# A change to a kernel

A Trainium2 kernel in raw Bass. Each change is traced through the code before it is run; then its result is given, and at the end why.

## The inputs

From the reference program:

~~~python
D_MODEL = 1024
BATCH = 1
SEQ = 256
DEPTH = 1
HEAD_DIM = 64
N_HEADS_MOBA = 8
N_HEADS_SB = 8
D_MOBA = N_HEADS_MOBA * HEAD_DIM
D_SB = N_HEADS_SB * HEAD_DIM
MOBA_BLOCK = 256
MOBA_TOP_K = 3
Q_CHUNK = 128
ROPE_THETA = 500000.0
ROPE_DIM = HEAD_DIM // 4
D_FF = 2816
FFN_RES = 0.5
EPS = 1e-6
D_IN = 3 * D_MOBA + 3 * D_SB + 2 * D_MODEL
NEG = -1e30
DEPTH_2 = 2
CHUNK = 64
N_MEM = 256
A_GROUPS = 4
A_GROUP_DIM = 128
A_WIDTH = A_GROUPS * A_GROUP_DIM
A_BLOCK = 128
FOX_HEADS = 8
FOX_HEAD_DIM = 64
FOX_WIDTH = FOX_HEADS * FOX_HEAD_DIM
Q_BLOCK = 128
POOL_WINDOWS = (2, 4, 8, 16)
POOL_GROUP_DIM = 128
POOL_WIDTH = len(POOL_WINDOWS) * POOL_GROUP_DIM
CONV_WIDTH = 512
CONV_K = 3
MIX_WIDTH = 1024
EVEN_IN = 2 * A_WIDTH + 3 * FOX_WIDTH + FOX_HEADS
ODD_IN = POOL_WIDTH + 3 * CONV_WIDTH
XA_HEADS = 4
XA_HEAD_DIM = 128
XA_WIDTH = XA_HEADS * XA_HEAD_DIM
D_FF_2 = -(-(8 * D_MODEL) // (3 * 256)) * 256
N_EVEN = (DEPTH_2 + 1) // 2
N_ODD = DEPTH_2 // 2
def setup_inputs(seed=0):
    out = dict(first_inputs(seed))
    for name, value in second_inputs(seed + 1).items():
        if name != "x":
            out[name + "_2"] = value
    return out
def setup_inputs(seed=0):
    import zlib
    import numpy as np
    out = dict(_drawn_inputs(seed))
    spreads = {}
    factors = {'b_gate': 8.0,
     'g_xa_2': 8.0,
     'g_mem_2': 5.558,
     'xa_gq_2': 8.0,
     'xa_gk_2': 8.0,
     'e_g_qn_2': 5.912,
     'e_g_kn_2': 5.207,
     'o_s_pool_2': 2.95}
    for name, (base, spread) in spreads.items():
        noise = np.random.default_rng([zlib.crc32(name.encode()), seed]).standard_normal(out[name].shape)
        drawn = base * np.exp(spread * noise) if base else spread * noise
        out[name] = __import__('jax').numpy.asarray(drawn.astype(out[name].dtype))
    for name, factor in factors.items():
        out[name] = (out[name] * factor).astype(out[name].dtype)
    return out
~~~

## The kernel

This version passes the check below. Parts that the changes do not touch are left out, as marked.

~~~python
from contextlib import ExitStack
import numpy as np
import concourse.bass as bass
from concourse import mybir
from concourse.alu_op_type import AluOpType as ALU
F32 = mybir.dt.float32
F32R = mybir.dt.float32r
I32 = mybir.dt.int32
U16 = mybir.dt.uint16
ACT = mybir.ActivationFunctionType
AX = mybir.AxisListType
P = 128
T = 256
NT = T // P
D = 1024
KT = D // P
# ... lines 17 to 21 left out
ROPE_HALF = 8
POOL_WINDOWS = (2, 4, 8, 16)
# ... lines 24 to 30 stand in the diff
          ("xq0", 4), ("xo0", 4), ("ffn2", 66), ("o_in", 16), ("o_out", 8), ("xq1", 4), ("xo1", 4), ("ffn3", 66)]
FIRST = {}
TOTAL = 0
for _name, _count in STREAM:
    FIRST[_name] = TOTAL
# ... lines 36 to 43 left out
    BEFORE.append(max([v for v in range(_u) if SLOT[v] == _s], default=None))
ROWS = [("ffn1_norm", 8), ("mix_norm", 8), ("ffn2_norm", 8), ("g_mix_2", 16), ("g_xa_2", 16),
        ("g_mem_2", 16), ("g_ffn_2", 16), ("o_s_pool_2", 4), ("o_conv_w_2", 12), ("e_b_s_2", 4),
        ("xa_gq_2", 2), ("xa_gk_2", 2), ("e_g_qn_2", 1), ("e_g_kn_2", 1)]
COL = {}
NCOL = 0
for _name, _count in ROWS:
    COL[_name] = NCOL
# ... lines 52 to 65 left out
SILU_SET = 18
def shape_constants():
    idx = np.arange(P)
    ident = np.eye(P, dtype=np.float32)
# ... lines 70 to 95 left out
def two_block_kernel(nc, d, out):
    ctx = ExitStack()
    with ctx:
        def sb(name, shape, dt=F32):
            return ctx.enter_context(nc.sbuf_tensor("sb_" + name, shape, dt))
        def sem(name):
            return ctx.enter_context(nc.semaphore(name))
# ... lines 103 to 106 left out
        aTh = sb("aTh", [P, KT, T], F32R)
        aTl = sb("aTl", [P, KT, T], F32R)
# ... lines 109 to 118 left out
        scores = sb("scores", [P, 2, 384])
        probs = sb("probs", [P, 4, 512])
# ... lines 121 to 123 left out
        ident = sb("ident", [P, P])
        tri = sb("tri", [P, P])
# ... lines 126 to 134 stand in the diff
        wf_hl_flat = sb("wf_hl", [P, 16 * (KT - 1) + P], F32R)
        wf_hl = wf_hl_flat[:, 0:16 * KT].rearrange("p (k c) -> p k c", k=KT)
        fT = sb("fT", [16, T])
        ssq = sb("ssq", [P, 24])
# ... lines 139 to 157 left out
        turn_p = sb("turn_p", [P, NT, ROPE_HALF])
# ... lines 159 to 161 left out
        gf = gates[:, :, :].rearrange("p t c -> p (t c)")
# ... lines 163 to 165 left out
        for t, m in ((0, 2), (0, 4), (1, 2)):
            raws.append(z[:, t, m:m + 2, :].rearrange("p m c -> p (m c)"))
        mem_x = gf[:, 0:NT * D].rearrange("p (t c) -> p t c", t=NT)
        kTm = [gf[:, D * l:D * l + D].rearrange("p (h t) -> p h t", h=4) for l in range(2)]
# ... lines 170 to 176 stand in the diff
        planesT = probs[:, 3, :].bitcast(U16)
        hT = probsT[:, 0, :].rearrange("p (k t) -> p k t", k=2)
# ... lines 179 to 192 left out
        bank = [ctx.enter_context(nc.psum_tensor(f"bank{i}", [P, 512], F32)) for i in range(8)]
# ... lines 194 to 202 left out
        FFN_FIRST_BANK = [2, 4, 2, 2]
# ... lines 204 to 208 left out
        AFTER_OUT = (2, 4, 5, 7, 8)
        loaded = [sem(f"loaded{i}") for i in range(NFFN)]
# ... lines 211 to 217 stand in the diff
        x_ready = sem("x_ready")
        x_pre = sem("x_pre")
        xt_psum = sem("xt_psum")
        a_high = sem("a_high")
        a_low = sem("a_low")
        ssq_done = sem("ssq_done")
# ... lines 224 to 230 left out
        planes_turned = sem("planes_turned")
# ... lines 232 to 247 stand in the diff
        cos_arg = sem("cos_arg")
        rope_tab = sem("rope_tab")
        rope_done = sem("rope_done")
# ... lines 251 to 258 stand in the diff
        wf_high = sem("wf_high")
# ... lines 260 to 289 left out
        ya_high = sem("ya_high")
# ... lines 291 to 298 stand in the diff
        memv_evac_d = sem("memv_evac_d")
# ... lines 300 to 335 left out
        xa_at = HeadSems("xa", cross=True)
# ... lines 337 to 343 stand in the diff
        QT_BANKS = [6, 6, 4, 4]
# ... lines 345 to 349 left out
        xv = d["x"][0].rearrange("(t p) c -> p t c", p=P)
        block = ctx.enter_context(nc.Block())
        @block.sync
        def _(sp):
# ... lines 354 to 357 left out
            def free_raw(u, c=0):
                if not isinstance(c, int):
                    sp.wait_ge(low_done, u - NFFN + 1 + 6 * c)
                    return
                u += 6 * c
                if BEFORE[u] is not None:
                    sp.wait_ge(low_done, BEFORE[u] + 1)
                if u in Z_FREE:
                    sp.wait_ge(units_used, Z_FREE[u])
# ... lines 367 to 374 left out
            def load_quarters(u, w):
                for i, (kq, h) in enumerate(QUARTERS):
                    free_raw(u + i)
                    for j in range(2):
                        dst = raws[SLOT[u + i]][:, 512 * j:512 * j + 512].rearrange("p (k n) -> p k n", k=2)
                        k0 = 4 * kq + 2 * j
                        sp.dma_start(dst, w[:, k0:k0 + 2, 256 * h:256 * h + 256]).then_inc(loaded[SLOT[u + i]], 16)
# ... lines 382 to 393 left out
            def load_ffn(f):
                u = FIRST[f"ffn{f}"]
                for i in range(4):
                    if f == 0 and i == 0:
# ... lines 398 to 411 stand in the diff
                    load_down(u + 64 + k, f, 2 * (NFC - 1) + k)
            def load_first_unit():
                for k in range(2):
# ... lines 415 to 421 stand in the diff
            for m, n0 in enumerate(W_IN_COLS):
                load_chunk(FIRST["w_in"] + 4 * m, w_in, n0)
# ... lines 424 to 456 left out
            for n in range(2):
                for t in range(NT):
                    sp.wait_ge(x_ready, 32 + 2 * n + t + 1)
                    sp.dma_start(ov[:, t, 512 * n:512 * n + 512], x[:, t, 512 * n:512 * n + 512])\
                      .then_inc(stored, 16)
            sp.wait_ge(stored, 64)
        @block.gpsimd
        def _(pool):
            links = [0]
            def link(ins):
                links[0] += 1
                ins.then_inc(pool_chain, 1)
                pool.wait_ge(pool_chain, links[0])
            pool.memset(zeros[:].bitcast(F32), 0.0).then_inc(const_set, 1)
# ... lines 471 to 478 stand in the diff
                c = slice(2 * stat, 2 * stat + 2)
                link(pool.tensor_scalar(msq[:, c], ssq[:, c], 1.0 / D, EPS, ALU.mult, ALU.add))
                pool.tensor_tensor(rstd[:, c], msq[:, c], half_neg[:, 0:2], ALU.pow).then_inc(rstd_ready, 1)
            def head_rstd(n, slot, count, width, scaled=False):
                pool.wait_ge(hssq_done, n + 1)
                a, b = (1.0, width * EPS) if scaled else (1.0 / width, EPS)
# ... lines 485 to 501 stand in the diff
            link(pool.tensor_copy(pos_f[:], pos_i[:]))
            for t in range(NT):
                ins = pool.tensor_scalar(ang[:, t, :], invf[:], pos_f[:, t:t + 1], None, ALU.mult)
            link(ins)
            MAGIC = 1.5 * 2.0 ** 23
            for _ in range(2):
# ... lines 508 to 511 left out
                for part in two_pi_parts():
                    for n_part in (turn_h[:].bitcast(F32), turn_l[:]):
                        link(pool.tensor_scalar(turn_p[:], n_part, part, None, ALU.mult))
# ... lines 515 to 522 stand in the diff
                pool.dma_start(gates[:, 0, 512 * i:512 * i + 512], bass.AP(bg.tensor, bg.offset + 512 * i, [[0, P], [1, 512]]))\
                    .then_inc(bias_in, 16)
            pool.wait_ge(units_used, 54)
            pool.dma_start(tri[:], d["c_tri"]).then_inc(consts_in, 16)
# ... lines 527 to 535 stand in the diff
            token_rstd(2, 2)
# ... lines 537 to 542 stand in the diff
                pool.wait_ge(units_used, FIRST["ffn1"] + 36 + 6 * i)
                pool.dma_start(final_gain[:, 512 * i:512 * i + 512], bass.AP(fn.tensor, fn.offset + 512 * i, [[0, P], [1, 512]]))\
                    .then_inc(fin_in, 16)
            pool.wait_ge(units_used, FIRST["ffn1"] + 48)
            pool.dma_start(gvB, bass.AP(gv.tensor, gv.offset, [[0, P], [1, 512]])).then_inc(gv_in, 16)
            pool.dma_start(wf[:], kview(d["e_w_in_2"][0])[:, :, 2560:2568]).then_inc(small_in, 16)
# ... lines 549 to 555 left out
            pool.wait_ge(a_high, 8 * MEM1_FILL + 8)
            pool.wait_ge(a_low, 8 * MEM1_FILL + 8)
            pool.dma_start(band, d["c_band"]).then_inc(band_in, 16)
            pool.dma_start(wpool, d["o_w_pool_2"][0].rearrange("g c d -> c g d")).then_inc(band_in, 16)
# ... lines 560 to 570 left out
        def _(act):
            links = [0]
            def link(ins):
                links[0] += 1
                ins.then_inc(act_chain, 1)
                act.wait_ge(act_chain, links[0])
            def copy(dst, src, scale=1.0):
                return act.activation(dst, src, ACT.Copy, scale=scale)
            def split(u, c=0):
                u = u + LEAD
                if isinstance(c, int):
                    u, c = u + 6 * c, 0
                    if u >= TOTAL:
                        return
                act.wait_ge(loaded[SLOT[u]], 32 * NTH[u] + 32 * c)
                if u >= NSPLIT:
                    act.wait_ge(units_used, u - NSPLIT + 1 + 6 * c)
                copy(wh[:, u % NSPLIT, :], raws[SLOT[u]]).then_inc(high_done, 1)
            def splits(u, n):
                for i in range(n):
# ... lines 591 to 604 stand in the diff
            def token_ssq(stat, src):
                for t in range(NT):
                    junk_free()
                    squares[0] += 1
                    act.activation(junk[:], src[:, t, :], ACT.Square,
                                   accum_out=ssq[:, 2 * stat + t:2 * stat + t + 1]).then_inc(ssq_done, 1)
# ... lines 611 to 614 left out
            def load_tables(number):
                act.add_instruction(mybir.InstLoadActFuncSet(name=nc.get_next_instruction_name(), act_func_set_id=number))
            def ffn(f, tail=None):
# ... lines 618 to 622 left out
                def ht_step(n, dst):
                    act.wait_ge(ht_psum, 2 * f + n)
                    copy(dst, bank[6][:, :]).then_inc(ht_high, 1)
# ... lines 626 to 630 left out
                def turned_step(c):
                    act.wait_ge(hT_joined, (NFC - 2) * f + c)
                    copy(hTh[:, :, :], hT).then_inc(ht_high, 1)
                def turn_hidden():
                    act.dma_start_transpose(planesT.rearrange("p (b r) -> p b r", r=P), planes).then_inc(planes_turned, 16)
                def body(c, turned, tail_chunk=False):
# ... lines 637 to 641 left out
                    act.wait_ge(units_used, u + 8 + 6 * c)
# ... lines 643 to 651 left out
                if f > 0:
                    xt_high(norm, 0)
                    if f > 1:
# ... lines 655 to 662 stand in the diff
                silu_step(0, FFN_FIRST_BANK[f])
# ... lines 664 to 669 left out
                ht_step(2, aTh[:, 6:8, :])
# ... lines 671 to 697 stand in the diff
            split(u0)
            token_ssq(1, x)
            act.wait_ge(ang_ready, 1)
            act.activation(turn_p[:], ang[:], ACT.Abs).then_inc(cos_arg, 1)
# ... lines 702 to 709 stand in the diff
                act.wait_ge(at.qt_psum, 2 * k + 1)
                copy(qkT[:, k, 0:2, :], bank[QT_BANKS[k]][:, :], scale).then_inc(at.qt_evac_a, 1)
            def mix_high(m):
                act.wait_ge(units_used, u0 + 4 * m + 4)
                copy(z[:, 0, m, :], bank[W_IN_BANKS[m]][:, :], rs(1, 0)).then_inc(mix_evac_a, 1)
# ... lines 715 to 730 left out
            def stick_step(at, heads, i):
# ... lines 732 to 736 left out
                act.activation(probs[:, i % 4, 0:384], scores[:, i % 2, :], ACT.Exp).then_inc(at.sb_probs, 1)
            def pt_step(at, i, width, src=bank[6]):
# ... lines 739 to 741 left out
                copy(probsT[:, i % 2, 0:width], src[:, 0:width]).then_inc(at.pt_evac, 1)
# ... lines 743 to 794 left out
            def merged_high(half):
                for g in (2 * half, 2 * half + 1):
                    act.wait_ge(mgt_psum, g + 1)
                    copy(yTh[:, 2 * g:2 * g + 2, :], bank[MERGED_BANKS[g]][:, :]).then_inc(mgt_high, 1)
            merged_high(0)
            splits(FIRST["w_out"], 3)
# ... lines 801 to 811 stand in the diff
            mk, u0 = FIRST["mem_k0"], FIRST["e_in"]
            token_ssq(MEM_STAT, mem_x)
            act.wait_ge(x_pre, 4)
            token_ssq(FINAL_STAT, x)
            def evac(n_units, bank_, stat, dst, done, func=ACT.Copy, tiles=(0,)):
                act.wait_ge(units_used, n_units)
# ... lines 818 to 821 left out
            def head_squares(src, done, dst=junk[:]):
# ... lines 823 to 828 left out
                act.activation(dst.rearrange("p (t c) -> p t c", t=NT), src, ACT.Square).then_inc(sq_done, 1)
# ... lines 830 to 837 left out
            copy(wf_hl[:, :, 0:8], wf[:, :, :]).then_inc(wf_high, 1)
# ... lines 839 to 974 left out
        def _(dve):
            links = [0]
            def link(ins):
                links[0] += 1
                ins.then_inc(dve_chain, 1)
                dve.wait_ge(dve_chain, links[0])
            def rs(stat, t):
                return rstd[:, 2 * stat + t:2 * stat + t + 1]
            def split(u, c=0):
                u = u + LEAD
                if isinstance(c, int):
                    u, c = u + 6 * c, 0
                    if u >= TOTAL:
                        return
                dve.wait_ge(high_done, u + 1 + 6 * c)
                dve.tensor_tensor(wl[:, u % NSPLIT, :], raws[SLOT[u]],
                                  wh[:, u % NSPLIT, :].bitcast(F32), ALU.subtract).then_inc(low_done, 1)
            def splits(u, n):
                for i in range(n):
                    split(u + i)
            def xt_low_pair(norm, g):
                fill, col = NORM_FILL[norm]
                dve.wait_ge(a_high, 8 * fill + 2 * g + 2)
                for j in range(2):
                    k = 2 * g + j
                    dve.scalar_tensor_tensor(aTl[:, k, :], bank[6 + g % 2][:, T * j:T * j + T],
                                             vecs[:, col + k:col + k + 1], aTh[:, k, :].bitcast(F32),
                                             ALU.mult, ALU.subtract).then_inc(a_low, 1)
            def xt_low(norm, half):
                for g in (2 * half, 2 * half + 1):
                    xt_low_pair(norm, g)
            def hand_over(alpha, banks, ready, done, norm, last_units):
                left = list(last_units)
                def update(half, t, a, b):
                    c = slice(512 * half + a, 512 * half + b)
                    return dve.scalar_tensor_tensor(x[:, t, c], bank[banks[half] + t][:, a:b], alpha, x[:, t, c],
                                                    ALU.mult, ALU.add)
# ... lines 1012 to 1033 left out
            def ffn(f, done, norm_after, tail=None):
                u, norm = FIRST[f"ffn{f}"], FFN_NORM[f]
                def mul_step(c, first_bank=0):
                    for t in range(NT):
                        dve.wait_ge(silu_done, 2 * NFC * f + t + 1 + 2 * c)
                        dve.scalar_tensor_tensor(hid[:, t, :], bank[first_bank + t][:, FC:2 * FC], rs(norm, t),
                                                 silu[:, t, :], ALU.mult, ALU.mult).then_inc(h_ready, 1)
                def ht_step(c, low, high):
                    dve.wait_ge(ht_high, NFC * f + c + 1)
                    dve.tensor_tensor(low, bank[6][:, :], high.bitcast(F32), ALU.subtract).then_inc(ht_low, 1)
                def join_step(c):
                    dve.wait_ge(planes_turned, 16 * (NFC - 2) * f + 16 * c)
                    turned = planesT.rearrange("p (h t k r) -> p h k t r", h=2, t=NT, k=2)
                    for h in range(2):
                        ins = dve.tensor_copy(hT_halves[:, h], turned[:, h])
                    ins.then_inc(hT_joined, 1)
                def turned_step(c):
                    dve.wait_ge(ht_high, NFC * f + c + 1)
                    dve.tensor_tensor(hTl[:, :, :], hT, hTh[:, :, :].bitcast(F32), ALU.subtract).then_inc(ht_low, 1)
                def body(c, turned):
                    for i in range(2):
                        split(u + 4 + i, c)
                    if turned:
                        join_step(c)
                        turned_step(c)
                    for i in range(2, 4):
                        split(u + 4 + i, c)
                    mul_step(c + 1)
# ... lines 1062 to 1067 stand in the diff
                body(0, False)
                with dve.Fori(1, NFC - 2, 1) as c:
                    body(c, True)
                body(NFC - 2, True)
                ht_step(NFC - 1, aTl[:, 6:8, :], aTh[:, 6:8, :])
                if tail is not None:
                    tail()
# ... lines 1075 to 1097 stand in the diff
            def evac(n_units, bank_, stat, dst, done):
                dve.wait_ge(units_used, n_units)
                dve.tensor_scalar(dst[:, 1, :], bank[bank_ + 1][:, :], rs(stat, 1), None, ALU.mult).then_inc(done, 1)
# ... lines 1101 to 1126 left out
            def scores_step(at, heads, i):
# ... lines 1128 to 1130 left out
                if i >= 2:
                    before = heads[i - 2][0]
# ... lines 1133 to 1229 left out
            def merge(n):
                a, b = slice(512 * n, 512 * n + 512), slice(D + 512 * n, D + 512 * n + 512)
                dve.wait_ge(units_used, FIRST["branch_moba"] + 2 + 2 * n)
                for t in range(NT):
                    link(dve.tensor_tensor(gates[:, t, a], gates[:, t, a], bank[4 - 4 * n + t][:, :], ALU.mult))
                    dve.tensor_tensor(gates[:, t, a], gates[:, t, a], gates[:, t, b], ALU.add).then_inc(mg_ready, 1)
            def merged_low(half):
                for g in (2 * half, 2 * half + 1):
                    dve.wait_ge(mgt_high, g + 1)
                    dve.tensor_tensor(yTl[:, 2 * g:2 * g + 2, :], bank[MERGED_BANKS[g]][:, :],
                                      yTh[:, 2 * g:2 * g + 2, :].bitcast(F32), ALU.subtract).then_inc(mgt_low, 1)
# ... lines 1241 to 1245 left out
            splits(FIRST["w_out"], 2)
            merged_low(1)
# ... lines 1248 to 1257 stand in the diff
                    dve.scalar_tensor_tensor(yTl[:, k, :], memT[:, k, :], vecs[:, col:col + 1],
                                             yTh[:, k, :].bitcast(F32), ALU.mult, ALU.subtract).then_inc(m0_low, 1)
            ffn(1, x_pre, None, memory_low)
# ... lines 1261 to 1265 left out
            for half in range(2):
                c = slice(512 * half, 512 * half + 512)
                for t in range(NT):
                    dve.scalar_tensor_tensor(x[:, t, c], x[:, t, c], rs(FINAL_STAT, t), final_gain[:, c],
                                             ALU.mult, ALU.mult).then_inc(x_ready, 1)
            splits(mk + 1, 3)
            def head_sums(n, slot, heads, src=junk[:]):
                dve.wait_ge(sq_done, n + 1)
                dve.tensor_reduce(hssq[:, slot, 0:NT * heads], src.rearrange("p (h c) -> p h c", h=NT * heads),
                                  AX.X, ALU.add).then_inc(hssq_done, 1)
# ... lines 1276 to 1283 left out
            def km_low(l):
                dve.wait_ge(km_psum, 2 * l + 2)
                dve.tensor_scalar(kTm[l][:, 2:4, :], bank[7][:, :].rearrange("p (h t) -> p h t", h=2),
                                  vecs[:, COL["xa_gk_2"] + l:COL["xa_gk_2"] + l + 1], None, ALU.mult).then_inc(km_evac[1], 1)
# ... lines 1288 to 1291 left out
            dve.tensor_tensor(wf_hl[:, :, 8:16], wf[:, :, :], wf_hl[:, :, 0:8].bitcast(F32), ALU.subtract).then_inc(wf_low, 1)
# ... lines 1293 to 1472 left out
            for g in range(2):
                dve.wait_ge(gbt_psum, g + 1)
                dve.tensor_tensor(convT[:, 2 * g:2 * g + 2, :], convT[:, 2 * g:2 * g + 2, :],
                                  bank[6 + g][:, :].rearrange("p (b t) -> p b t", b=2), ALU.mult).then_inc(yd_ready, 1)
            for g in range(2):
                dve.wait_ge(yd_high, g + 1)
                dve.tensor_tensor(yTl[:, 4 + 2 * g:6 + 2 * g, :], convT[:, 2 * g:2 * g + 2, :],
                                  yTh[:, 4 + 2 * g:6 + 2 * g, :].bitcast(F32), ALU.subtract).then_inc(yd_low, 1)
# ... lines 1481 to 1485 left out
        def _(pe):
            def tok(t):
                return slice(P * t, P * t + P)
# ... lines 1489 to 1492 left out
            def square(u, k0, lh, ll, banks, start, stop, c=0, halfway=None):
# ... lines 1494 to 1501 left out
                ins.then_inc(units_used, 1)
            def first_unit():
                for k in range(2):
                    pe.wait_ge(first_high if k == 0 else high_done, 1)
                    pe.wait_ge(a_high, k + 1)
# ... lines 1507 to 1514 stand in the diff
                    pe.wait_ge(first_low if k == 0 else low_done, 1)
                    for t in range(NT):
                        ins = pe.matmul(bank[FFN_FIRST_BANK[0] + t][:, :], aTh[:, k, tok(t)], wl[:, 0, w], start=False, stop=False)
                ins.then_inc(units_used, 1)
            def chunk(u, banks, ready=None, lh=aTh, ll=aTl, before=None, begun=0):
                for i in range(begun, 4):
                    if before is not None and i in before:
                        before[i]()
                    second = None
                    if ready is not None:
                        sem_, n = ready
                        if i == 0:
                            pe.wait_ge(sem_, n + 1)
                            second = lambda: pe.wait_ge(sem_, n + 2)
                        else:
                            pe.wait_ge(sem_, n + 2 * i + 2)
                    square(u + i, 2 * i, lh, ll, banks, i == 0, i == 3, halfway=second)
            def transposes(dst, tiles):
                for j in range(2):
                    for t in range(NT):
                        ins = pe.transpose(dst[:, T * j + P * t:T * j + P * t + P], tiles(j, t), ident[:])
# ... lines 1536 to 1557 stand in the diff
                    for t in range(NT):
# ... lines 1559 to 1571 left out
                def down_unit(c, k, start=False):
# ... lines 1573 to 1575 left out
                            ins = down(u + 8 + k, k, n, t, start, False, hTh, hTl)
# ... lines 1577 to 1583 stand in the diff
                down_unit(0, 1)
# ... lines 1585 to 1592 left out
                gate_up(c)
# ... lines 1594 to 1605 stand in the diff
                        if n == 1 and t == 1 and norm_after is not None:
                            xt_half(norm_after, 0)
                        for k in range(2):
                            ins = down(u + 64 + k, k, n, t, False, k == 1, aTh[:, 6:8, :], aTl[:, 6:8, :])
                            if n == 1 and t == 1:
                                ins.then_inc(units_used, 1)
# ... lines 1612 to 1617 left out
            pe.wait_ge(const_set, 1)
# ... lines 1619 to 1643 stand in the diff
                    pe.wait_ge(at.qt_evac_a, k)
                    pe.wait_ge(at.qt_evac_d, k)
                for g in range(2):
                    transposes(bank[QT_BANKS[k] + g], lambda j, t: z[:, t, m, tok(2 * g + j)]).then_inc(at.qt_psum, 1)
# ... lines 1648 to 1657 left out
            def scores(at, heads, members):
# ... lines 1659 to 1703 left out
            def mix_steps(v):
                if v in MIX_SCORES:
                    i = 2 * MIX_SCORES.index(v)
                    scores(mix_at, MIX_HEADS, (i, i + 1))
                if v in MIX_PV:
# ... lines 1709 to 1720 stand in the diff
                    evacuated(3)
# ... lines 1722 to 1764 left out
            for i in range(8):
                if i == 2:
# ... lines 1767 to 1779 stand in the diff
                for g in range(2):
                    transposes(bank[6 + g], lambda j, t: kz[l][:, t, tok(2 * g + j)]).then_inc(km_psum, 1)
# ... lines 1782 to 1961 left out
            def blocks_t(src, first, done):
                for g in range(2):
                    transposes(bank[first + g], lambda j, t: src[:, t, tok(2 * g + j)]).then_inc(done, 1)
# ... lines 1965 to 1972 left out
            for i in range(8):
# ... lines 1974 to 1981 left out
                out_unit("o_out", OUT_8, i, [0, 2], halfway=(lambda: xt_half(7, 0)) if i == 7 else None)
# ... lines 1983 to 1994 stand in the diff
    nc = bacc.Bacc("TRN2", target_bir_lowering=False, num_devices=1)
# ... lines 1996 to 2001 stand in the diff
    out = nc.dram_tensor("out", (1, T, D), F32, kind="ExternalOutput").ap()
# ... lines 2003 to 2005 left out
~~~

## The check

Each version is built for the chip and then run in the instruction-level simulator with its race detector on. The run must end, and the outputs must be finite and agree with the reference within bounds. A version can fail by a data race, a semaphore race, a deadlock, NaN or inf, wrong values, a read of memory that it has not written, or a refusal by the build. The simulator fills memory that was never written with NaN and refuses most reads of bytes that still belong to an earlier tile.

## Change 1, to the kernel above

~~~diff
--- before.py
+++ after.py
@@ -24,7 +24,7 @@
 UNIT = 1024
 NRAW = 3
 NSPLIT = 6
-WARM_UP = (6, 2)
+WARM_UP = 8
 LEAD = 4
 STREAM = [("ffn0", 66), ("w_in", 40), ("branch_sb", 4), ("branch_moba", 4), ("w_out", 8),
           ("ffn1", 66), ("mem_k0", 4), ("mem_v0", 4), ("e_in", 20), ("mem_k1", 4), ("mem_v1", 4), ("e_out", 8),
@@ -126,9 +126,7 @@
         ones = sb("ones", [P, 384])
         causal = sb("causal", [P, 384])
         strict = sb("strict", [P, 384])
-        vrows = sb("vrows", [NCOL, P])
         vecs = sb("vecs", [P, NCOL])
-        ws_raw = probs[:, 0, :].rearrange("p (g s) -> p g s", g=4)
         wsT = sb("wsT", [P, 4, P])
         bfB = sb("bfB", [P, 8])
         wf = sb("wf", [P, KT, 8])
@@ -170,7 +168,8 @@
         memT = gf[:, NT * D:].rearrange("p (k t) -> p k t", k=KT)
         band = gf[:, NT * D:NT * D + 4 * 384].rearrange("p (g t) -> p g t", g=4)
         wpool = gf[:, NT * D + 4 * 384:].rearrange("p (g d) -> p g d", g=4)
-        gain_rows = scores[0:KT, 0, 0:P]
+        xT = gf[:, 0:KT * T].rearrange("p (k t) -> p k t", k=KT)
+        xsq = gf[:, KT * T:2 * KT * T]
         hid = scores[:, :, 0:FC]
         hid_halves = scores[:, :, :].bitcast(U16).rearrange("p t (c h) -> p h t c", h=2)[:, :, :, 0:FC]
         planes = probs[:, 2, :].bitcast(U16)
@@ -211,7 +210,13 @@
         high_done = sem("high_done")
         low_done = sem("low_done")
         units_used = sem("units_used")
-        x_loaded = [sem(f"x_loaded{i}") for i in range(3)]
+        xt_in = [sem(f"xt_in{i}") for i in range(3)]
+        x_in = sem("x_in")
+        vecs_in = sem("vecs_in")
+        xsq_done = sem("xsq_done")
+        xsq_added = sem("xsq_added")
+        xsq_psum = sem("xsq_psum")
+        memt_in = sem("memt_in")
         first_loaded = sem("first_loaded")
         first_high = sem("first_high")
         first_low = sem("first_low")
@@ -232,16 +237,11 @@
         hT_joined = sem("hT_joined")
         acc_done = sem("acc_done")
         consts_in = sem("consts_in")
-        rows_in = sem("rows_in")
-        rows_set = sem("rows_set")
-        gain_in = sem("gain_in")
-        vecs_psum = sem("vecs_psum")
         m0_high = sem("m0_high")
         m0_low = sem("m0_low")
         km_psum = sem("km_psum")
         km_evac = [sem("km_evac_a"), sem("km_evac_d")]
         sb_gated = sem("sb_gated")
-        vecs_ready = sem("vecs_ready")
         const_set = sem("const_set")
         pos_in = sem("pos_in")
         ang_ready = sem("ang_ready")
@@ -251,8 +251,6 @@
         bias_in = sem("bias_in")
         small_in = sem("small_in")
         ws_in = sem("ws_in")
-        ws_psum = sem("ws_psum")
-        ws_copied = sem("ws_copied")
         ws_ready = sem("ws_ready")
         gv_in = sem("gv_in")
         ident_in = sem("ident_in")
@@ -291,8 +289,6 @@
         ya_low = sem("ya_low")
         fin_in = sem("fin_in")
         mem_in = sem("mem_in")
-        mt_psum = sem("mt_psum")
-        mt_evac = [sem("mt_evac_a"), sem("mt_evac_d")]
         memk_evac_a = sem("memk_evac_a")
         memk_evac_d = sem("memk_evac_d")
         memv_evac_a = sem("memv_evac_a")
@@ -337,7 +333,6 @@
         MIX_HEADS = [("sb", h) for h in range(8)] + [("moba", h) for h in range(8)]
         FOX_HEADS = [("fox", h) for h in range(8)]
         MERGED_BANKS = [6, 7, 0, 1]
-        MEM_BANKS = [7, 0, 1, 6]
         XA_T_BANKS = [6, 3]
         XA_Y_BANKS = [7, 2]
         A_LAG = 3
@@ -398,14 +393,21 @@
                         load_first_unit()
                     else:
                         load_gate_up(u + i, f, i, 0)
+                    if f == 0 and i == 0:
+                        sp.dma_start(xT[:, 2:4, :], d["h_xT"][:, 2:4, :]).then_inc(xt_in[1], 16)
                     if f == 0 and i == 1:
-                        sp.dma_start(x[:, :, 512:D], xv[:, :, 512:D]).then_inc(x_loaded[2], 16)
+                        sp.dma_start(xT[:, 4:KT, :], d["h_xT"][:, 4:KT, :]).then_inc(xt_in[2], 16)
+                if f == 0:
+                    sp.dma_start(ident[:], d["c_ident"]).then_inc(ident_in, 16)
                 def load_pass(c):
                     for i in range(4):
                         load_gate_up(u + 4 + i, f, i, c + 1, c)
                     for k in range(2):
                         load_down(u + 8 + k, f, 2 * c + k, c)
                 load_pass(0)
+                if f == 0:
+                    for t in range(NT):
+                        sp.dma_start(x[:, t, :], xv[:, t, :]).then_inc(x_in, 16)
                 with sp.Fori(1, NFC - 1, 1) as c:
                     load_pass(c)
                 for k in range(2):
@@ -415,7 +417,6 @@
                     for g in range(2):
                         sp.dma_start(raw[:, 0, 512 * k + FC * g:512 * k + FC * g + FC], ffn_w[0][g][:, k, 0:FC])\
                           .then_inc(first_loaded if k == 0 else loaded[0], 16)
-            sp.dma_start(x[:, :, 0:T], xv[:, :, 0:T]).then_inc(x_loaded[0], 16)
             load_ffn(0)
             w_in, w_sb, w_mo = kview(d["w_in"][0]), kview(d["w_branch_sb"][0]), kview(d["w_branch_moba"][0])
             w_o = kview(d["w_out"][0])
@@ -471,8 +472,6 @@
             pool.memset(half_neg[:], -0.5).then_inc(const_set, 1)
             pool.memset(wf_hl_flat[:, 16 * KT:].bitcast(F32), 0.0).then_inc(const_set, 1)
             pool.memset(ones[:], 1.0).then_inc(const_set, 1)
-            pool.memset(vrows[:], 1.0).then_inc(rows_set, 1)
-            pool.wait_ge(rows_set, 1)
             pool.wait_ge(const_set, 4)
             def token_rstd(stat, n):
                 pool.wait_ge(ssq_done, 2 * (n + 1))
@@ -485,17 +484,17 @@
                 link(pool.tensor_scalar(hmsq[:, slot, 0:count], hssq[:, slot, 0:count], a, b, ALU.mult, ALU.add))
                 pool.tensor_tensor(hr[:, slot, 0:count], hmsq[:, slot, 0:count], half_neg[:, 0:count], ALU.pow)\
                     .then_inc(hr_ready, 1)
+            for h in range(2):
+                a = h * KT * T // 2
+                pool.wait_ge(xsq_done, h + 1)
+                link(pool.tensor_tensor(xsq[:, a:a + 2 * T], xsq[:, a:a + 2 * T], xsq[:, a + 2 * T:a + 4 * T], ALU.add))
+                pool.tensor_tensor(xsq[:, a:a + T], xsq[:, a:a + T], xsq[:, a + T:a + 2 * T], ALU.add).then_inc(xsq_added, 1)
             token_rstd(0, 0)
             pool.wait_ge(units_used, 12)
             pool.dma_start(pos_i[:], d["positions"].rearrange("b (t p) -> p (b t)", p=P),
                            allow_slow_non_contiguous=True).then_inc(pos_in, 16)
             fr = d["c_inv_freq"]
             pool.dma_start(invf[:], bass.AP(fr.tensor, fr.offset, [[0, P], [1, ROPE_HALF]])).then_inc(pos_in, 16)
-            for name, count in ROWS[1:]:
-                src = d[name]
-                width = 64 if name in ("e_g_qn_2", "e_g_kn_2") else P
-                flat = bass.AP(src.tensor, src.offset, [[width, count], [1, width]])
-                pool.dma_start(vrows[COL[name]:COL[name] + count, 0:width], flat).then_inc(rows_in, 16)
             bf = d["e_b_f_2"]
             pool.dma_start(bfB[:], bass.AP(bf.tensor, bf.offset, [[0, P], [1, 8]])).then_inc(small_in, 16)
             pool.wait_ge(pos_in, 32)
@@ -515,8 +514,6 @@
                         link(pool.tensor_tensor(ang[:], ang[:], turn_p[:], ALU.subtract))
             pi = float(np.nextafter(np.float32(np.pi), np.float32(0)))
             pool.tensor_scalar(ang[:], ang[:], pi, -pi, ALU.min, ALU.max).then_inc(ang_ready, 1)
-            pool.wait_ge(cos_arg, 1)
-            pool.tensor_scalar(turn_p[:], turn_p[:], -1.0, float(np.pi / 2), ALU.mult, ALU.add).then_inc(cos_arg, 1)
             bg = d["b_gate"]
             for i in range(4):
                 pool.wait_ge(units_used, 30 + 6 * i)
@@ -527,9 +524,11 @@
             pool.dma_start(causal[:], d["c_causal"]).then_inc(consts_in, 16)
             pool.wait_ge(units_used, 60)
             pool.dma_start(strict[:], d["c_strict"]).then_inc(consts_in, 16)
-            pool.dma_start(ws_raw, d["e_w_s_2"][0].rearrange("g t s -> t g s")).then_inc(ws_in, 16)
+            pool.dma_start(wsT[:, :, :], d["h_wsT"]).then_inc(ws_in, 16)
+            pool.wait_ge(cos_arg, 1)
+            pool.tensor_scalar(turn_p[:], turn_p[:], -1.0, float(np.pi / 2), ALU.mult, ALU.add).then_inc(cos_arg, 1)
             token_rstd(1, 1)
-            pool.wait_ge(ws_copied, 1)
+            pool.wait_ge(ws_in, 16)
             pool.wait_ge(rstd_ready, 2)
             pool.memset(wsT[64:P, :, 0:64], 0.0).then_inc(ws_ready, 1)
             pool.wait_ge(ws_ready, 1)
@@ -537,6 +536,8 @@
             fn, mm, gv = d["final_norm"], d["mem_2"], d["e_g_v_2"]
             mv = mm[0].rearrange("(t p) c -> p t c", p=P)
             for i in range(4):
+                pool.wait_ge(units_used, FIRST["ffn1"] + 9 + 6 * i)
+                pool.dma_start(memT[:, 2 * i:2 * i + 2, :], d["h_memT"][:, 2 * i:2 * i + 2, :]).then_inc(memt_in, 16)
                 pool.wait_ge(units_used, FIRST["ffn1"] + 12 + 6 * i)
                 pool.dma_start(mem_x[:, :, 256 * i:256 * i + 256], mv[:, :, 256 * i:256 * i + 256]).then_inc(mem_in, 16)
             for i in range(2):
@@ -591,14 +592,14 @@
                     split(u + i)
             def xt_high_pair(norm, g):
                 col = NORM_FILL[norm][1]
-                act.wait_ge(xt_psum, 4 * norm + g + 1)
+                act.wait_ge(xt_psum, 4 * (norm - 1) + g + 1)
                 for j in range(2):
                     copy(aTh[:, 2 * g + j, :], bank[6 + g % 2][:, T * j:T * j + T],
                          vecs[:, col + 2 * g + j:col + 2 * g + j + 1]).then_inc(a_high, 1)
             def xt_high(norm, half):
                 for g in (2 * half, 2 * half + 1):
                     xt_high_pair(norm, g)
-            squares = [0]
+            squares = [NT]
             def junk_free():
                 if squares[0]:
                     act.wait_ge(ssq_done, squares[0])
@@ -655,8 +656,9 @@
                         splits(u - 2, 2)
                     xt_high(norm, 1)
                 split(u)
-                token_ssq(norm, x)
-                load_tables(SILU_SET)
+                if f > 0:
+                    token_ssq(norm, x)
+                    load_tables(SILU_SET)
                 split(u + 1)
                 rstd_known(norm)
                 act.wait_ge(units_used, u + 4)
@@ -671,27 +673,33 @@
                 if tail is not None:
                     tail()
                 splits(u + 64, 2)
-            act.dma_start(ident[:], d["c_ident"]).then_inc(ident_in, 16)
-            act.dma_start(gain_rows, d["ffn1_norm"][0].rearrange("(k p) -> k p", p=P)).then_inc(gain_in, 16)
-            act.dma_start(x[:, :, T:512], xv[:, :, T:512]).then_inc(x_loaded[1], 16)
+            act.dma_start(xT[:, 0:2, :], d["h_xT"][:, 0:2, :]).then_inc(xt_in[0], 16)
+            act.dma_start(vecs[:], d["h_vecs"]).then_inc(vecs_in, 16)
             load_tables(SILU_SET)
-            act.wait_ge(vecs_psum, 1)
-            copy(vecs[:, 0:KT], bank[2][:, 0:KT]).then_inc(vecs_ready, 1)
-            act.wait_ge(vecs_ready, 1)
-            xt_high_pair(0, 0)
+            def first_xt_high(a, b):
+                for k in range(a, b):
+                    copy(aTh[:, k, :], xT[:, k, :], vecs[:, k:k + 1]).then_inc(a_high, 1)
+            def first_squares(h):
+                a = h * KT * T // 2
+                act.activation(xsq[:, a:a + 4 * T], gf[:, a:a + 4 * T], ACT.Square).then_inc(xsq_done, 1)
+            act.wait_ge(vecs_in, 16)
+            act.wait_ge(xt_in[0], 16)
+            first_xt_high(0, 1)
             act.wait_ge(first_loaded, 32)
             copy(wh[:, 0, 0:512], raw[:, 0, 0:512]).then_inc(first_high, 1)
+            first_xt_high(1, 2)
             act.wait_ge(loaded[0], 32)
             copy(wh[:, 0, 512:UNIT], raw[:, 0, 512:UNIT]).then_inc(high_done, 1)
-            xt_high_pair(0, 1)
-            splits(1 - LEAD, 2)
-            xt_high(0, 1)
+            act.wait_ge(xt_in[1], 16)
+            first_xt_high(2, 4)
+            split(1 - LEAD)
+            act.wait_ge(xt_in[2], 16)
+            first_xt_high(4, KT)
+            split(2 - LEAD)
+            first_squares(0)
             split(3 - LEAD)
-            def rest_of_vecs():
-                act.wait_ge(vecs_psum, 2)
-                copy(vecs[:, KT:NCOL], bank[7][:, KT:NCOL]).then_inc(vecs_ready, 1)
-                act.wait_ge(vecs_ready, 2)
-            ffn(0, rest_of_vecs)
+            first_squares(1)
+            ffn(0)
             u0 = FIRST["w_in"]
             xt_high(1, 0)
             xt_high(1, 1)
@@ -702,8 +710,6 @@
             act.activation(sin_t[:], ang[:], ACT.Sin).then_inc(rope_tab, 1)
             act.wait_ge(cos_arg, 2)
             act.activation(cos_t[:], turn_p[:], ACT.Sin).then_inc(rope_tab, 1)
-            act.wait_ge(ws_psum, 1)
-            copy(wsT[:, :, :], bank[4][:, :]).then_inc(ws_copied, 1)
             splits(u0 + 1, 3)
             rstd_known(1)
             def qt_evac(at, k, scale):
@@ -801,11 +807,8 @@
             merged_high(1)
             splits(FIRST["w_out"] + 3, 5)
             def memory_high():
-                for g in (0, 2):
-                    act.wait_ge(mt_psum, g + 1)
-                    copy(memT[:, 2 * g:2 * g + 2, :], bank[MEM_BANKS[g]][:, :]).then_inc(mt_evac[0], 1)
+                act.wait_ge(memt_in, 64)
                 for k in range(KT):
-                    act.wait_ge(mt_evac[k // 2 % 2], k // 4 + 1)
                     col = COL["g_mem_2"] + k
                     copy(yTh[:, k, :], memT[:, k, :], vecs[:, col:col + 1]).then_inc(m0_high, 1)
             ffn(1, memory_high)
@@ -1062,6 +1065,8 @@
                     for i in range(2):
                         split(u + 8 + i, c)
                 splits(u, 2)
+                if f == 0:
+                    first_sums()
                 mul_step(0, FFN_FIRST_BANK[f])
                 splits(u + 2, 2)
                 ht_step(0, hTl[:, :, :], hTh[:, :, :])
@@ -1075,23 +1080,33 @@
                 split(u + 64)
                 hand_over(ffn_alpha[f], [2, 4], [(acc_done, 3 * f + 1), (acc_done, 3 * f + 2), (acc_done, 3 * f + 3),
                                                  (units_used, u + 66)], done, norm_after, [u + 65])
-            dve.wait_ge(vecs_ready, 1)
-            xt_low_pair(0, 0)
+            def first_xt_low(k):
+                dve.wait_ge(a_high, k + 1)
+                dve.scalar_tensor_tensor(aTl[:, k, :], xT[:, k, :], vecs[:, k:k + 1], aTh[:, k, :].bitcast(F32),
+                                         ALU.mult, ALU.subtract).then_inc(a_low, 1)
+            first_xt_low(0)
             dve.wait_ge(first_high, 1)
             dve.tensor_tensor(wl[:, 0, 0:512], raw[:, 0, 0:512], wh[:, 0, 0:512].bitcast(F32), ALU.subtract)\
                .then_inc(first_low, 1)
+            first_xt_low(1)
             dve.wait_ge(high_done, 1)
             dve.tensor_tensor(wl[:, 0, 512:UNIT], raw[:, 0, 512:UNIT], wh[:, 0, 512:UNIT].bitcast(F32), ALU.subtract)\
                .then_inc(low_done, 1)
-            xt_low_pair(0, 1)
-            splits(1 - LEAD, 2)
-            xt_low(0, 1)
-            split(3 - LEAD)
-            def rest_of_vecs():
-                dve.wait_ge(vecs_ready, 2)
+            first_xt_low(2)
+            first_xt_low(3)
+            split(1 - LEAD)
+            for k in range(4, KT):
+                first_xt_low(k)
+            splits(2 - LEAD, 2)
+            def first_sums():
+                dve.wait_ge(xsq_psum, 1)
+                dve.tensor_copy(ssq[:, 0:NT], bank[7][:, 0:16:8]).then_inc(ssq_done, NT)
+            def before_hand_over():
+                dve.wait_ge(vecs_in, 16)
                 col = COL["e_g_qn_2"]
                 link(dve.tensor_scalar(vecs[0:64, col:col + 1], vecs[0:64, col:col + 1], 0.125, None, ALU.mult))
-            ffn(0, x_ready, 1, rest_of_vecs)
+                dve.wait_ge(x_in, 32)
+            ffn(0, x_ready, 1, before_hand_over)
             u0 = FIRST["w_in"]
             dve.wait_ge(rstd_ready, RSTD_ORDER[1] + 1)
             dve.wait_ge(consts_in, 48)
@@ -1248,10 +1263,6 @@
             splits(FIRST["w_out"] + 2, 5)
             hand_over_units("w_out", 7, 8, [4, 2], 2)
             def memory_low():
-                for g in (1, 3):
-                    dve.wait_ge(mt_psum, g + 1)
-                    dve.tensor_copy(memT[:, 2 * g:2 * g + 2, :], bank[MEM_BANKS[g]][:, :].rearrange("p (k t) -> p k t", k=2))\
-                       .then_inc(mt_evac[1], 1)
                 for k in range(KT):
                     dve.wait_ge(m0_high, k + 1)
                     col = COL["g_mem_2"] + k
@@ -1507,8 +1518,6 @@
                     w = slice(512 * k, 512 * k + 512)
                     for t in range(NT):
                         pe.matmul(bank[FFN_FIRST_BANK[0] + t][:, :], aTh[:, k, tok(t)], wh[:, 0, w], start=k == 0, stop=False)
-                    if k == 0:
-                        xt_first(1)
                     pe.wait_ge(a_low, k + 1)
                     for t in range(NT):
                         pe.matmul(bank[FFN_FIRST_BANK[0] + t][:, :], aTl[:, k, tok(t)], wh[:, 0, w], start=False, stop=False)
@@ -1536,22 +1545,24 @@
                 return ins
             def a_ready(norm):
                 return a_low, 8 * NORM_FILL[norm][0]
-            def xt_first(g):
-                pe.wait_ge(x_loaded[g], 16)
-                transposes(bank[6 + g], lambda j, t: x[:, t, tok(2 * g + j)]).then_inc(xt_psum, 1)
             def xt_half(norm, half):
                 fill = NORM_FILL[norm][0]
-                if norm == 0:
-                    pe.wait_ge(x_loaded[2], 16)
                 for g in (2 * half, 2 * half + 1):
                     if norm in AFTER_OUT and half == 0:
                         pe.wait_ge(x_ready, 4 * (norm - 1) + g + 1)
-                    elif norm > 0 and g % 2 == 0:
+                    elif g % 2 == 0:
                         pe.wait_ge(x_ready, 4 * (norm - 1) + 2 * half + 2)
                     if g >= 2:
                         pe.wait_ge(a_low, 8 * fill + 2 * g - 2)
                     transposes(bank[6 + g % 2], lambda j, t: x[:, t, tok(2 * g + j)]).then_inc(xt_psum, 1)
-            def ffn(f, norm_after, middle=None, late=None):
+            def sum_squares():
+                pe.wait_ge(xsq_added, 2)
+                for t in range(NT):
+                    for h in range(2):
+                        a = h * KT * T // 2 + P * t
+                        ins = pe.matmul(bank[7][:, 8 * t:8 * t + 8], xsq[:, a:a + P], ones[:, 0:8], start=h == 0, stop=h == 1)
+                ins.then_inc(xsq_psum, 1)
+            def ffn(f, norm_after):
                 u, norm = FIRST[f"ffn{f}"], FFN_NORM[f]
                 acc = [[bank[2 + 2 * n + t] for n in range(2)] for t in range(NT)]
                 def transpose_hidden(c):
@@ -1577,7 +1588,11 @@
                     ins.then_inc(units_used, 1)
                 if f == 0:
                     first_unit()
-                chunk(u, FFN_FIRST_BANK[f], a_ready(norm), before={1: lambda: xt_half(norm, 1)}, begun=1 if f == 0 else 0)
+                    chunk(u, FFN_FIRST_BANK[f], a_ready(norm), begun=1)
+                    sum_squares()
+                    pe.wait_ge(ident_in, 16)
+                else:
+                    chunk(u, FFN_FIRST_BANK[f], a_ready(norm), before={1: lambda: xt_half(norm, 1)})
                 gate_up(0, lambda: transpose_hidden(0))
                 pe.wait_ge(ht_low, NFC * f + 1)
                 down_unit(0, 0, True)
@@ -1594,12 +1609,8 @@
                 pe.wait_ge(ht_low, NFC * f + 1 + c)
                 down_unit(c, 0)
                 transpose_hidden(c + 1)
-                if middle is not None:
-                    middle()
                 down_unit(c, 1)
                 pe.wait_ge(ht_low, NFC * f + NFC)
-                if late is not None:
-                    late()
                 pe.wait_ge(low_done, u + 66)
                 for n in range(2):
                     for t in range(NT):
@@ -1619,25 +1630,10 @@
             def warm_up(n):
                 for _ in range(n):
                     pe.matmul(bank[0][:, :], zeros[:, 0:P], zeros[:, :], start=True, stop=True)
-            warm_up(WARM_UP[0])
-            pe.wait_ge(ident_in, 16)
-            pe.wait_ge(gain_in, 16)
-            pe.transpose(bank[2][:, 0:KT], gain_rows, ident[0:KT, 0:KT]).then_inc(vecs_psum, 1)
-            xt_first(0)
-            warm_up(WARM_UP[1])
+            warm_up(WARM_UP)
             pe.wait_ge(const_set, 4)
-            def rest_of_vecs():
-                pe.wait_ge(rows_in, 16 * (len(ROWS) - 1))
-                pe.transpose(bank[7][:, 0:NCOL], vrows[:, :], ident[0:NCOL, 0:NCOL]).then_inc(vecs_psum, 1)
-            def vecs_known():
-                pe.wait_ge(vecs_ready, 2)
-            ffn(0, 1, rest_of_vecs, vecs_known)
+            ffn(0, 1)
             u0 = FIRST["w_in"]
-            def spatial_weights():
-                pe.wait_ge(ws_in, 16)
-                for g in range(4):
-                    ins = pe.transpose(bank[4][:, tok(g)], ws_raw[:, g, :], ident[:])
-                ins.then_inc(ws_psum, 1)
             def qt(at, k, m, ready):
                 ready()
                 if k >= 1:
@@ -1709,12 +1705,10 @@
                     outputs(mix_at, MIX_HEADS, MIX_PV.index(v), lambda kind: z[:, :, 2 if kind == "sb" else 5, :])
                 if v in MIX_T:
                     transpose_probs(mix_at, MIX_HEADS, MIX_T.index(v))
-            chunk(u0, 0, a_ready(1), before={1: lambda: xt_half(1, 1), 2: spatial_weights})
+            chunk(u0, 0, a_ready(1), before={1: lambda: xt_half(1, 1)})
             for v in range(4, 44):
                 if v == 6:
                     qt(mix_at, 0, 0, lambda: evacuated(1))
-                if v == 8:
-                    pe.wait_ge(ws_copied, 1)
                 if v == 10:
                     qt(mix_at, 1, 1, lambda: evacuated(2))
                 if v == 13:
@@ -1767,13 +1761,7 @@
                     merged_half(1)
                 pe.wait_ge(mgt_low, OUT_8[i][1] + 1)
                 out_unit("w_out", OUT_8, i, [4, 2], halfway=(lambda: xt_half(2, 0)) if i == 7 else None)
-            def memory_transposes(gs):
-                for g in gs:
-                    transposes(bank[MEM_BANKS[g]], lambda j, t: mem_x[:, t, tok(2 * g + j)]).then_inc(mt_psum, 1)
-            def memory_first():
-                pe.wait_ge(mem_in, 64)
-                memory_transposes((0, 1, 2))
-            ffn(1, None, memory_first, lambda: memory_transposes((3,)))
+            ffn(1, None)
             mk, u0 = FIRST["mem_k0"], FIRST["e_in"]
             def km_transposes(l, n_normed):
                 pe.wait_ge(heads_normed, n_normed)
@@ -1983,12 +1971,22 @@
             cross(1)
             ffn(3, None)
 RSTD_ORDER = {0: 0, 1: 1, 2: 2, 9: 3, 10: 4, 3: 5, 4: 6, 5: 7, 6: 8, 7: 9, 8: 10}
-INPUTS = ["x", "positions", "ffn1_norm", "ffn1_w_gate", "ffn1_w_up", "ffn1_w_down", "mix_norm", "w_in", "b_gate",
-          "w_branch_moba", "w_branch_sb", "w_out", "ffn2_norm", "ffn2_w_gate", "ffn2_w_up", "ffn2_w_down",
-          "final_norm", "mem_2", "g_mix_2", "g_xa_2", "g_mem_2", "xa_wq_2", "xa_wkv_2", "xa_wo_2", "xa_gq_2",
-          "xa_gk_2", "g_ffn_2", "w_gate_2", "w_up_2", "w_down_2", "e_w_in_2", "e_b_f_2", "e_g_v_2", "e_w_s_2",
-          "e_b_s_2", "e_g_qn_2", "e_g_kn_2", "e_w_out_2", "o_w_in_2", "o_w_pool_2", "o_s_pool_2", "o_conv_w_2",
-          "o_w_out_2"]
+INPUTS = ["x", "positions", "ffn1_w_gate", "ffn1_w_up", "ffn1_w_down", "w_in", "b_gate",
+          "w_branch_moba", "w_branch_sb", "w_out", "ffn2_w_gate", "ffn2_w_up", "ffn2_w_down",
+          "final_norm", "mem_2", "xa_wq_2", "xa_wkv_2", "xa_wo_2",
+          "w_gate_2", "w_up_2", "w_down_2", "e_w_in_2", "e_b_f_2", "e_g_v_2",
+          "e_w_out_2", "o_w_in_2", "o_w_pool_2", "o_w_out_2"]
+def k_tiles(a):
+    return a.reshape(-1, P, a.shape[-1]).transpose(1, 0, 2)
+def host_layouts(inputs):
+    vecs = []
+    for name, count in ROWS:
+        rows = np.asarray(inputs[name], np.float32).reshape(count, -1)
+        cols = np.ones((P, count), np.float32)
+        cols[0:rows.shape[1], :] = rows.T
+        vecs.append(cols)
+    return {"h_xT": k_tiles(inputs["x"][0].T), "h_memT": k_tiles(inputs["mem_2"][0].T),
+            "h_vecs": np.concatenate(vecs, axis=1), "h_wsT": inputs["e_w_s_2"][0].transpose(2, 0, 1)}
 def kernel(**inputs):
     import concourse.bacc as bacc
     from concourse.bass_utils import run_bass_kernel_spmd
@@ -1996,6 +1994,7 @@
     arrays, aps = {}, {}
     for name in INPUTS:
         arrays[name] = np.ascontiguousarray(inputs[name])
+    arrays.update({name: np.ascontiguousarray(a) for name, a in host_layouts(inputs).items()})
     arrays.update(shape_constants())
     for name, a in arrays.items():
         aps[name] = nc.dram_tensor(name, a.shape, mybir.dt.from_np(a.dtype), kind="ExternalInput").ap()
~~~

### Trace

1. The hunks, in order.
- `WARM_UP` becomes 8. `vrows` and `ws_raw` go.
- `xT = gf[:, 0:2048]` and `xsq = gf[:, 2048:4096]` appear; `gain_rows` goes.
- Semaphores: `xt_in[3]`, `x_in`, `vecs_in`, `xsq_done`, `xsq_added`, `xsq_psum`, `memt_in` are new; `x_loaded`, `rows_in`, `rows_set`, `gain_in`, `vecs_psum`, `vecs_ready`, `ws_psum`, `ws_copied`, `mt_psum`, `mt_evac` go.
- SP: loads of `xT`, `ident`, then `x` after `load_pass(0)`.
- Pool: `xsq` adds; `wsT` by DMA; the `cos_arg` step moves later; `memT` by DMA.
- ACT: first fill from `xT`, squares, `xt_psum` numbering, `squares = [NT]`.
- DVE: `first_xt_low`, `first_sums`, `before_hand_over`, `memory_low`.
- PE: `sum_squares` into bank 7, transposes removed.
- Host: `host_layouts`, `INPUTS`.

2. Host shapes. `inputs["x"][0].T` is [1024, 256]; `k_tiles` gives [8,128,256] transposed to [128, 8, 256], which matches `xT`. `h_memT` has the same form. `h_vecs` joins ROWS in COL order to [128, 128 or so], with ones below row 64 for the two 64-wide gains, as `vrows` preset to 1.0 did. Row sum: 24+64+4+12+4+4+2 = 114 = NCOL. `e_w_s_2[0].transpose(2,0,1)` takes [g,t,s] to [s,g,t]. The old path read "g t s -> t g s" and transposed each [t,s] to [s,t]; the two agree. For `o_conv_w_2`, count 12, reshape(12,-1) matches the flat `[[width,count],[1,width]]` read with width 128. `dt.from_np` sees float32.

3. `INPUTS` loses `ffn1_norm`, `mix_norm`, `ffn2_norm`, the gains, `e_b_f_2`, `e_g_v_2`, `e_w_s_2`, and others. Is a removed name still read? The new list has "w_gate_2 ... e_w_in_2, e_b_f_2, e_g_v_2, e_w_out_2", so those two remain. `d["e_w_s_2"]`, `d["ffn1_norm"]` and the loop over `ROWS[1:]` were the printed users and all are deleted. No other printed line reads a dropped one through `d`.

4. First arrivals. ACT queues `xT[:, 0:2]` on `xt_in[0]` and `vecs`; SP queues `xT[:,2:4]` on `xt_in[1]` and `xT[:,4:8]` on `xt_in[2]`. ACT waits `vecs_in` 16 and `xt_in[0]` 16, then copies k=0,1; `xt_in[1]` precedes k=2,3; `xt_in[2]` precedes 4..7. `a_high` reaches 8. DVE's `first_xt_low(k)` waits `a_high >= k+1`, which implies ACT saw both DMAs. `a_low` reaches 8, so fill 0 ends at the same counts as the old version, and `8*fill` elsewhere holds.

5. Deadlock at the head? ACT: copy 0, `first_high`, copy 1, `high_done` 1, copies 2–3, split 1, copies 4–7, split 2, squares 0, split 3, squares 1. DVE: low 0, `first_low`, low 1, `low_done` 1, lows 2,3, split 1 (`high_done` 2), lows 4–7, splits 2,3. Each DVE wait names an ACT item earlier in the same order. SP units 1–3 use raws slots; the raws include `z` slots, not `gf`, and SP's `ident` load follows unit 3's loads. Slot reuse through `BEFORE` needs `low_done` of an earlier unit, which DVE supplies without `ident`. No cycle shows.

6. Squares. `first_squares(0)` reads `gf[:, 0:1024]` and writes `xsq[:, 0:1024]`; h=1 reads 1024:2048 and writes 1024:2048. Pool, h=0: adds `xsq[0:512]` and `xsq[512:1024]` under `link`, then `xsq[0:256] += xsq[256:512]`. The second instruction has no link after it, but the h=1 step touches disjoint bytes. `xsq_added` reaches 2. The two increments come from one engine on ordered instructions. PE waits 2 and sums partitions with columns `P*t` of each half: h=0 base 0, h=1 base 1024. Each half folds four k blocks of 256 tokens. The result at `bank[7][:, 8t:8t+8]` is token t*128+p's sum of squares on partition p. `ones` is set by Pool before `const_set` 4, and PE waits that.

7. Do the matmul dtypes agree? `xsq` and `ones` are both F32, as `gates` is F32 by its F32 uses in `tensor_tensor` and DMA. Is a group's `start` in one bank hazardous? t=0: start, stop; t=1: start clears bits of the bank, but t=0's group is finished and its data stays. The Trainium skill's PSUM page says only the bits clear, so both sums survive.

8. Bank 7 then. DVE copies `bank[7][:, 0:16:8]`, two columns, to `ssq[:, 0:2]`, `.then_inc(ssq_done, NT)`: an increment of 2 on a compute instruction. The language rule says compute semaphores "can" increment by 1, and the skill's overview says "compute semaphores by 1". Is 2 refused? A DMA uses 16 through the same field; nothing printed tests a builder limit on a compute amount. The note on Bass lists "Can increment by 1", which is permission. This stays a mild risk.

9. Counting `ssq_done`: 2 after DVE. ACT's next `token_ssq(1, x)` has `squares = [2]`, so `junk_free` waits 2, then increments to 3, 4. Pool's `token_rstd(1,1)` waits 4. Is there a race of two incrementing engines? ACT waits for 2 before its own increments, so the value 2 comes only from DVE. Pool's `token_rstd(0,0)` waits 2 and reads `ssq[:,0:2]`, written by DVE.

10. Who overwrites bank 7 after `sum_squares`? In `ffn(0)`, bank 6 takes hidden transposes and banks 0–5 the gates and accumulators, FFN_FIRST_BANK[0] = 2. The next printed bank-7 write is `xt_half(1, 0)`, g=1, which waits `x_ready`, after DVE's `first_sums` in DVE order. DVE's increment follows by its hand-over, so that read is done. The old `vecs` transpose in bank 7 is gone.

11. DVE order: `first_sums` sits after `splits(u, 2)`, and PE's `sum_squares` needs `chunk(u,...)`, i.e. units 1–3, whose `low_done` came earlier. ACT in `ffn(0)`: `split(u)`, `split(u+1)` with LEAD 4 are units 4, 5, then `rstd_known(0)`, needing Pool, DVE and PE. DVE's `splits(u,2)` needs `high_done` 5, 6, both issued before `rstd_known`. Units 4,5 on ACT need `loaded`, from SP before `load_pass(0)` is blocked. No cycle.

12. `gf` reuse. `xT`/`xsq` fill all 4096 columns of `gates`. Pool's `b_gate` DMA writes `gates[:, 0, ...]` after `units_used >= 30`; PE's increments follow `sum_squares`' wait, hence ACT squares; but `xT` is also read by DVE lows, closed by `a_low` 8 waited for by unit 3. PE's own read of `xsq` precedes unit 4's increment in FIFO order. `memT` is `gf[:, 2048:]`, `gates` token 1; its DMA waits `units_used >= FIRST["ffn1"]+9`, past `merge`, whose transposes precede `ffn1`'s units. `tri`, `causal` and the rest are separate tensors. `memT` was formerly written at mid-`ffn1` too, and `mem_x` at 0:2048 keeps its guard.

13. Who reads `memT`? ACT waits `memt_in >= 64` (four DMAs, the full count), then DVE follows `m0_high`. DVE's `memory_low` has no own `memt_in` wait, but `m0_high` is incremented after ACT's wait, so order is transitive. DVE also reads `vecs`, unmodified except `e_g_qn_2`.

14. `x` on SP: two DMAs on `x_in`, total 32. DVE waits `x_in >= 32` before `hand_over(0)`. Does ACT or PE read `x` earlier? `token_ssq(0, x)` is removed, and `xt_half(1,...)` waits `x_ready`, as does ACT through the transposes. `before_hand_over` waits `vecs_in` and scales `vecs[0:64, e_g_qn_2]`, linked; ACT's reads of other columns are disjoint, and readers of that column come later.

15. `xt_psum` numbering: old norm 0 gave 4 increments, now none, and the only printed consumer subtracts 4. `xt_half` with norm ≥ 1 and `g % 2 == 0` waits `4*(norm-1)+2*half+2`, except for a norm in `AFTER_OUT` with half 0, unchanged. `ident_in` is waited by PE before `gate_up`'s transposes.

16. Pool's `cos_arg` step now follows the DMAs gated by `units_used` 60. ACT's `Abs` comes after `token_ssq(1, x)`, after `ffn(0)`. Formerly Pool waited `cos_arg` before the `b_gate` loads; now those proceed sooner. `ws_in` on `wsT`: Pool waits 16, then memsets `wsT[64:128, :, 0:64]`, then `ws_ready`. Partition start 64 is as before. `ACT` waits `cos_arg` 2, which needs units 60 and ACT's own earlier `Abs`. `consts_in` 48 needs units 60.

17. `ws_in` freed `probs[:, 0]`, and bank 4 loses its spatial transposes with both `ws_copied` waits; `qt` in banks 6, 4 keeps `evacuated` waits. First `qt` use of bank 4 is k=2, after `evacuated(3)`. W_IN uses of bank 4 rested on that wait at v=8 for ACT's copy of the spatial transposes, which is gone; the hand-over read of bank 4 by DVE must finish before `w_in` writes it, and `xt_half(1, 1)` waits on `x_ready` 4, all updates. Closed.

18. Forecast: no step ended in a failure. The riskiest new access is `xsq`/`xT` inside `gates`, closed by PE order ahead of `units_used` 30; the increment by NT on `ssq_done` is the remaining small doubt. The change is expected to run and agree.

Verdict before the run: it passes the check (chance of passing: 77 in 100).

### Result

The version failed with a data race.

~~~text
RaceCondition: Single-core race (core 0)
READ(sb_gates) without proper synchronization with prior op WRITE(sb_gates) that updates mem_in to 64, but this READ only waited on mem_in >= 48. The prior op is SDMA packets on SWDGE queue 0 (qPoolDynamic) engines 0,1,2,3,4,5,6,7,8,9,10,11,12,13,14,15 (#18 on engine 0).
Prior Instruction I-1094 :  PL DMACopy wait:S[units_used]>=152 out=[dt.float32@sb_gates_set+768:[[4096, 128], [1024, 2], [1, 256]]] in=[dt.float32@mem_2_set+768:[[1024, 128], [131072, 2], [1, 256]]] queue=qPoolDynamic mode=Copy oob_is_err=True cce_op=AluOpType.bypass single_packet=False ant_dge_precooked=False  update:S[mem_in]+=16
Current Instruction I-1892 : ACT Activation wait:S[ssq_done]>=6 out=[dt.float32@sb_junk_set:[[1024, 128], [1, 1024]], dt.float32@sb_ssq_set+18:[[24, 128], [1, 1]]] in=[dt.float32@sb_gates_set:[[4096, 128], [1, 1024]], 0, 1, 0] func=ActivationFunctionType.Square  update:S[ssq_done]++1
~~~

## Trying a fix

The message names ACT's Square over `gates` columns 0 to 1023, writing `ssq` column 18: the first read of `token_ssq(MEM_STAT, mem_x)`. The prior write is Pool's fourth `mem_x` DMA, offset 768, issued at `units_used` 152, which is FIRST["ffn1"] 122 + 12 + 18, and raising `mem_in` to 64. Before the change, PE waited `mem_in` 64 and transposed `mem_x`; ACT inherited that through `mt_psum`. Deleting `memory_first` removed the only printed wait on `mem_in`. Its substitute, `memt_in` 64, covers the `memT` DMAs. The last of these follows only the third `mem_x` DMA on Pool's queue, which fits the reported 48. A repair can give ACT the full count before its squares. Waiting directly before `token_ssq` serves both token tiles. The `memT`, `wsT`, `vecs` and `x` loads keep their own waits.

~~~diff
--- before.py
+++ after.py
@@ -814,4 +814,5 @@
             ffn(1, memory_high)
             mk, u0 = FIRST["mem_k0"], FIRST["e_in"]
+            act.wait_ge(mem_in, 64)
             token_ssq(MEM_STAT, mem_x)
             act.wait_ge(x_pre, 4)
~~~

Four DMAs of 16 make exactly 64, so all of `mem_x` has landed before either square. The wait should not deadlock: the last DMA needs `units_used` 152, inside `ffn(1)`, while the ACT wait comes after that block. Later readers of the statistic and writers of `kTm` follow ACT's squares through `ssq_done`. The remaining risk is a second ordering that the deleted memory transposes supplied to left-out lines, or a wrong value not yet compared. Chance of passing: 84 in 100.

The patched version passed the check.

The run confirms that the added wait clears the reported race and that no other fault shows; the patched version was not run on a chip. The patch cures the fault with one wait for the full count and keeps all of the change. The forecast's "writers of `kTm` follow ACT's squares through `ssq_done`" rests in part on left-out lines. A wait at the head of `memory_high` would also serve, but earlier than needed.

## Why change 1 failed

The Trainium skill's page on DMA decides the case: only the full semaphore count means that a load's data has landed. A count on one group of loads does not vouch for a load issued after that group. Before the change ACT held the full count only at second hand, through PE's wait and `mt_psum`. A chip has no guarantee either: stale squares there are possible, though not run.

The trace in hindsight. Step 12 went wrong: "`mem_x` at 0:2048 keeps its guard." The `units_used` wait it had in view protects the bytes being overwritten, not the reader of the loaded data. Step 1 listed `mt_psum` as removed without the `pe.wait_ge(mem_in, 64)` deleted beside it, and step 13 followed only `memT`.

The printed code was enough to raise the doubt, though not to exclude a wait in left-out lines: Pool still runs `.then_inc(mem_in, 16)` four times, and the context line `token_ssq(MEM_STAT, mem_x)` still reads the buffer. A search for waits on `mem_in` would have shown that none was left in print.

Step 2 calls `h_vecs` "128 or so" columns wide; its own sum, 114, is right. Step 3 first counts `e_b_f_2` and `e_g_v_2` among the names that `INPUTS` loses; the new list keeps both, as its later sentence says. Step 12 also says that `memT` was formerly written at mid-`ffn1` too; the old transposes stood in `middle` and `late`, after the loop of passes, so that write came near the end of `ffn1`. Step 8's doubt about an increment by NT was unfounded for this check, since the version built and the patched version passed.

To carry over. When a change deletes a consumer of a DMA-loaded buffer, list the waits deleted with it and find, for each remaining reader of that buffer, a path of waits that shows that the whole load has landed; the full count of a load issued earlier says nothing of one issued after it.
